# A change to a kernel

A Trainium2 kernel in raw Bass. Each change is traced through the code before it is run; then its result is given, and at the end why.

## The inputs

From the reference program:

~~~python
D_MODEL = 1024
BATCH = 1
SEQ = 256
DEPTH = 2
GRID_W = 64
NA_HEADS = 8
NA_HEAD_DIM = 64
NA_WIDTH = NA_HEADS * NA_HEAD_DIM
NA_ROWS = 8
NA_COLS = 16
Q_BLOCK_COLS = 16
KEY_BAND_COLS = Q_BLOCK_COLS + NA_COLS
N_COL_BLOCKS = GRID_W // Q_BLOCK_COLS
F_GROUPS = 4
F_GROUP_DIM = 128
F_WIDTH = F_GROUPS * F_GROUP_DIM
IN_COLS = 3 * NA_WIDTH + F_WIDTH + 2 * D_MODEL
D_FF = 2816
RMS_EPS = 1e-6
HEAD_DIM = 64
ROT_DIM = HEAD_DIM // 4
ROPE_THETA = 500000.0
NORM_EPS = 1e-6
Q_BLOCK = 128
SB_HEADS = 4
NSA_HEADS = 8
NSA_GROUPS = 2
NSA_HPG = NSA_HEADS // NSA_GROUPS
NSA_CMP_LEN = 32
NSA_CMP_STRIDE = 16
NSA_CMP_HIDDEN = 2 * HEAD_DIM
NSA_SEL_LEN = 64
NSA_SEL_N = 16
NSA_WINDOW = 512
NSA_FORCED_SCORE = 1.0e4
DSA_HEADS = 4
DSA_IDX_HEADS = 8
DSA_IDX_DIM = 32
DSA_IDX_ROT = DSA_IDX_DIM // 4
DSA_TOPK = 256
SB_W = SB_HEADS * HEAD_DIM
NSA_QW = NSA_HEADS * HEAD_DIM
NSA_KVW = NSA_GROUPS * HEAD_DIM
DSA_QW = DSA_HEADS * HEAD_DIM
D_IN = sum(IN_WIDTHS)
def setup_inputs(seed=0):
    out = dict(first_inputs(seed))
    for name, value in second_inputs(seed + 1).items():
        if name != "x":
            out[name + "_2"] = value
    return out
def setup_inputs(seed=0):
    import zlib
    import numpy as np
    out = dict(_drawn_inputs(seed))
    spreads = {}
    factors = {'ffn1_norm_2': 3.031,
     'nsa_q_norm_2': 8.0,
     'nsa_k_norm_2': 8.0,
     'dsa_q_norm_2': 8.0,
     'dsa_k_norm_2': 8.0,
     'ffn2_norm_2': 4.496}
    for name, (base, spread) in spreads.items():
        noise = np.random.default_rng([zlib.crc32(name.encode()), seed]).standard_normal(out[name].shape)
        drawn = base * np.exp(spread * noise) if base else spread * noise
        out[name] = jnp.asarray(drawn.astype(out[name].dtype))
    for name, factor in factors.items():
        out[name] = (out[name] * factor).astype(out[name].dtype)
    return out
~~~

## The kernel

This version passes the check below. Parts that the changes do not touch are left out, as marked.

~~~python
from contextlib import ExitStack
import numpy as np
from concourse import mybir
F32 = mybir.dt.float32
F32R = mybir.dt.float32r
ACT = mybir.ActivationFunctionType
ALU = mybir.AluOpType
AX = mybir.AxisListType
P = 128
D = 1024
KD = D // P
T = 256
TT = T // P
DFF = 2816
FC = DFF // P
LAYERS = 2
HALF = 512
CH = 1024
SLOT = 3 * CH
EPS = 1e-6
MASKED = -1.0e30
# ... lines 22 to 26 left out
SCALE = DH ** -0.5
PAIRS = NA_HEADS // 2
MIX1_SLOTS = 16
SB_HEADS, NSA_HEADS, NSA_GROUPS, DSA_HEADS = 4, 8, 2, 4
IDX_HEADS, IDX_DIM, TOPK = 8, 32, 64
# ... lines 32 to 35 left out
class Stream:
    def __init__(self, nc, sb, sem, dram):
        self.nc, self.dram = nc, dram
        self.raw = [sb("w_raw_front", [P, 2, 2 * CH], F32), sb("w_raw_back", [P, 2, CH], F32)]
        self.hi = [sb("w_hi_front", [P, 2, 2 * CH], F32R), sb("w_hi_back", [P, 2, CH], F32R)]
        self.lo = [sb("w_lo_front", [P, 2, 2 * CH], F32R), sb("w_lo_back", [P, 2, CH], F32R)]
        self.loaded = [[sem(f"w_{part}_loaded{i}") for i in range(2)] for part in ("front", "back")]
        self.hi_done = [sem("w_front_hi"), sem("w_back_hi")]
        self.split = [sem("w_front_split"), sem("w_back_split")]
        self.used = [sem("w_front_used"), sem("w_back_used")]
    def load(self, sp, part, slot, parity):
        sp.wait_ge(self.split[part], slot + 1)
        at = slice(0, 2 * CH) if part == 0 else slice(2 * CH, SLOT)
# ... lines 49 to 55 left out
    def round_hi(self, act, part, base, slot):
        parity = slot % 2
        act.wait_ge(self.loaded[part][parity], 8 * (base + slot - parity) + 16)
        act.wait_ge(self.used[part], (base + slot) * (2 - part) + 2 - part)
        self.nc.scalar.copy(self.hi[part][:, parity], self.raw[part][:, parity]).then_inc(
            self.hi_done[part], 1)
    def round_half(self, act, base, slot, c, done):
        parity = slot % 2
        act.wait_ge(self.loaded[0][parity], 8 * (base + slot - parity) + 16)
        act.wait_ge(self.used[0], (base + slot) * 2 + 2)
        at = slice(c * CH, (c + 1) * CH)
        self.nc.scalar.copy(self.hi[0][:, parity, at], self.raw[0][:, parity, at]).then_inc(done, 1)
# ... lines 68 to 70 left out
    def rest(self, eng, part, slot, parity):
        eng.wait_ge(self.hi_done[part], slot + 1)
        eng.wait_ge(self.split[part], slot + 2)
        eng.tensor_tensor(
            self.lo[part][:, parity], self.raw[part][:, parity],
            self.hi[part][:, parity].bitcast(F32), ALU.subtract).then_inc(self.split[part], 1)
    def rest_half(self, eng, slot, parity, c, came, count, done):
        eng.wait_ge(came, count)
        eng.wait_ge(self.split[0], slot + 2)
        at = slice(c * CH, (c + 1) * CH)
# ... lines 81 to 99 stand in the diff
    def chunk(self, pe, base, slot, c):
        part = c // 2
        if c != 1:
            pe.wait_ge(self.split[part], base + slot + 3)
        return self.parts(slot, c)
    def parts(self, slot, c):
        part = c // 2
        at = slice((c % 2) * CH, (c % 2) * CH + CH)
# ... lines 108 to 110 left out
    def wait_taken(self, eng, base, slot, c):
        if c == 2:
            eng.wait_ge(self.used[1], base + slot + 3)
        else:
            eng.wait_ge(self.used[0], (base + slot) * 2 + 4 + c + 1)
# ... lines 116 to 122 left out
        self.sem = {name: sem(prefix + name) for name in totals}
        self.totals = totals
        self.made = {name: 0 for name in totals}
    def inc(self, instruction, name):
        self.made[name] += 1
        instruction.then_inc(self.sem[name], 1)
    def need(self, eng, layer, name, k):
        eng.wait_ge(self.sem[name], layer * self.totals[name] + k)
    def after(self, eng, name):
        eng.wait_ge(self.sem[name], self.made[name])
# ... lines 133 to 141 left out
def shared_state(nc, sb, ps, sem):
# ... lines 143 to 147 left out
    s.ones = sb("ones", [P, P], F32)
    s.rms = sb("rms", [P, 2 * TT], F32)
    s.rcol = sb("inv_rms", [P, 2 * TT], F32)
    s.rbc = sb("inv_rms_rows", [P, T], F32)
    s.scrap = sb("scrap", [P, 2], F32)
    with ExitStack() as own:
        s.xlh = own.enter_context(nc.sbuf_tensor("xt_lo_hi", [P, KD, 2, T], F32R))
    s.over = sb("gate_store", [P, KD, 2, T], F32)
    s.xl, s.xh = s.xlh[:, :, 0], s.xlh[:, :, 1]
    s.xn = sb("xn_lo_hi", [P, KD, 2, T], F32R)
# ... lines 158 to 164 stand in the diff
        s.hl = own.enter_context(nc.sbuf_tensor("hidden_lo", [P, 2, T], F32R))
    s.over_h = sb("turned_store", [P, 2, 4, P], F32)
    s.ident = sb("identity", [P, P], F32)
    s.pj = [ps(f"ps_proj{i}", [P, HALF], F32) for i in range(2)]
    s.py = [ps(f"ps_y{i}", [P, HALF], F32) for i in range(4)]
    s.pa = [ps(f"ps_aux{i}", [P, HALF], F32) for i in range(2)]
    s.x_ready = sem("x_ready")
    s.y_bank = sem("y_bank")
    s.sq_ready = sem("sq_ready")
    s.sums_ready = sem("sums_ready")
# ... lines 175 to 181 stand in the diff
    s.rescaled = sem("rescaled")
# ... lines 183 to 185 left out
    s.half_split = sem("half_split")
# ... lines 187 to 195 left out
def spread_count(n):
    return n + 1 + (n > X2)
SUMS = ((0, 1), (1, 2), (2, 4), (4, 6), (6, 8))
SUM_OF = (0, 1, 2, 2, 3, 3, 4, 4)
NS = len(SUMS)
def y_region(s, c0, c1):
    at = (c0 % 2) * T
# ... lines 203 to 206 left out
def squares(s, n, p):
    s.nc.scalar.wait_ge(s.x_ready, NS * n + SUM_OF[2 * p + 1] + 1)
    s.nc.scalar.activation(s.squares[:, p], s.x[:, 2 * p:2 * p + 2].rearrange("p k t -> p (k t)"),
                           ACT.Square).then_inc(s.sq_ready, 1)
def root(s, n):
    nc, act = s.nc, s.nc.scalar
    act.wait_ge(s.ms_done, n + 1)
    if n == X2:
        for j, bias in ((0, s.eps[:, 0:1]), (1, s.eps_square)):
            for i in range(TT):
                last = nc.scalar.activation(s.rms[:, (1 - j) * TT + i:(1 - j) * TT + i + 1],
                                            s.py[2 * i][:, j:j + 1], ACT.Sqrt, bias=bias,
                                            scale=1.0 / D)
        last.then_inc(s.rms_ready, 1)
# ... lines 221 to 238 stand in the diff
    act.wait_ge(s.rows_done, spread_count(n) + 1)
    s.nc.scalar.copy(s.first_rows, s.py[3][:, 0:T]).then_inc(s.rbc_ready, 1)
def joint_gains(s):
# ... lines 242 to 245 left out
    nc.vector.tensor_tensor(s.joint_weights[:, :, 1], s.fgain[:], s.fgain[:],
                            ALU.mult).then_inc(s.joint_ready, 1)
    dve.wait_ge(s.joint_ready, 1)
    nc.vector.tensor_scalar(s.joint_weights[:, :, 1], s.joint_weights[:, :, 1], EPS, None, ALU.add)
    nc.vector.tensor_tensor(s.gains[X2], s.fgain[:], s.par2_all[:, 0, 0:KD],
                            ALU.mult).then_inc(s.joint_ready, 1)
# ... lines 252 to 257 left out
def lead_scalar(s, w, base, slot0, n):
# ... lines 259 to 269 left out
    for k in range(KD):
        act.wait_ge(s.x_ready, NS * n + SUM_OF[k] + 1)
        nc.scalar.activation(s.xh[:, k], s.x[:, k], ACT.Copy,
                             scale=g[:, k:k + 1]).then_inc(s.xh_ready, 1)
        if k % 2 == 1:
            squares(s, n, k // 2)
def first_scalar(s, w):
# ... lines 277 to 299 stand in the diff
    c0, c1 = SUMS[j]
# ... lines 301 to 305 left out
    s.nc.vector.scalar_tensor_tensor(xs, y_region(s, c0, c1), factor, xs, ALU.mult,
                                     ALU.add).then_inc(s.x_ready, 1)
def enter(s, w, n, came):
    nc, dve = s.nc, s.nc.vector
    g = s.gains[n]
    def add(j):
# ... lines 312 to 314 left out
    def low(k):
        dve.wait_ge(s.xh_ready, KD * n + k + 1)
        nc.vector.scalar_tensor_tensor(s.xl[:, k], s.x[:, k], g[:, k:k + 1],
                                       s.xh[:, k].bitcast(F32), ALU.mult, ALU.subtract).then_inc(
            s.xl_ready, 1)
# ... lines 320 to 330 left out
def first_enter(s, w):
    nc, dve = s.nc, s.nc.vector
    g = s.gains[0]
    def low(k):
        dve.wait_ge(s.xh_ready, k + 1)
        nc.vector.scalar_tensor_tensor(s.xl[:, k], s.x[:, k], g[:, k:k + 1],
                                       s.xh[:, k].bitcast(F32), ALU.mult, ALU.subtract).then_inc(
            s.xl_ready, 1)
    dve.wait_ge(s.x_came[0], 16)
# ... lines 340 to 357 stand in the diff
        dve.wait_ge(s.sq_ready, KD // 2 * n + p + 1)
        if p > 1:
            dve.wait_ge(s.sums_ready, 4 * n + p - 1)
        nc.vector.tensor_tensor(s.squares[:, 0], s.squares[:, 0], s.squares[:, p],
                                ALU.add).then_inc(s.sums_ready, 1)
    dve.wait_ge(s.sums_ready, 4 * n + 3)
    nc.vector.tensor_tensor(s.squares[:, 0, 0:T], s.squares[:, 0, 0:T], s.squares[:, 0, T:2 * T],
                            ALU.add).then_inc(s.sums_ready, 1)
def inverse(s, n):
    s.nc.vector.wait_ge(s.rms_ready, n + 1)
    width = 2 * TT if n == X2 else TT
    s.nc.vector.reciprocal(s.rcol[:, 0:width], s.rms[:, 0:width]).then_inc(s.rcol_ready, 1)
def inverse_rows(s, n):
    s.nc.vector.wait_ge(s.rows_done, spread_count(n))
    s.nc.vector.tensor_copy(s.rbc[:], s.py[1][:, 0:T]).then_inc(s.rbc_ready, 1)
def mean_squares(s, n):
    nc, pe = s.nc, s.nc.tensor
    pe.wait_ge(s.sums_ready, 4 * n + 4)
    for i in range(TT):
        last = nc.tensor.matmul(s.py[0][:, i:i + 1], s.squares[:, 0, i * P:(i + 1) * P],
                                s.ones[:, 0:1])
    last.then_inc(s.ms_done, 1)
JOINT_AT = {3: (0,), 4: (1,), 5: (2, 3)}
def joint_squares(s, n, p):
    nc, pe = s.nc, s.nc.tensor
    pe.wait_ge(s.sq_ready, KD // 2 * n + p + 1)
    for kk in range(2):
        k = 2 * p + kk
        for i in range(TT):
            at = kk * T + i * P
            last = nc.tensor.matmul(s.py[2 * i][:, 0:2], s.squares[:, p, at:at + P],
# ... lines 389 to 400 stand in the diff
    nc = s.nc
    hi, lo = part
    cols = slice(k * P, (k + 1) * P)
    def by_hi():
        return nc.tensor.matmul(bank[:], hi[:, cols], s.xlh[:, k].rearrange("p j t -> p (j t)"),
                                start=k == 0, stop=k == KD - 1)
    if k == 0:
        by_hi()
    last = nc.tensor.matmul(bank[:, 0:T], lo[:, cols], s.xh[:, k], start=False, stop=False)
    if k > 0:
        last = by_hi()
    return last
def by_high(s, bank, part, k):
    nc = s.nc
    hi, lo = part
# ... lines 416 to 418 left out
def by_low(s, bank, part, k):
    hi, _ = part
# ... lines 421 to 423 left out
    gate, bank = w.parts(slot, 0), s.pj[slot % 2]
# ... lines 425 to 430 left out
        last = s.nc.tensor.matmul(bank[:, 0:T], gate[1][:, k * P:(k + 1) * P], s.xh[:, k],
                                  start=False, stop=k == KD - 1)
    w.taken(last, 0)
    part, bank = w.parts(slot, 1), s.pa[slot % 2]
    for k in range(KD):
        last = by_both(s, bank, part, k)
    w.taken(last, 1)
def ffn_first(s, w, base, slot0, n):
    pe = s.nc.tensor
    gate0, up0 = w.chunk(pe, base, slot0, 0), w.chunk(pe, base, slot0, 1)
    gate1, up1 = w.parts(slot0 + 1, 0), w.parts(slot0 + 1, 1)
# ... lines 442 to 444 left out
        for bank, part in three:
# ... lines 446 to 450 left out
        for bank, part in three:
# ... lines 452 to 454 left out
    for k in range(2, KD):
        wait_x(s, n, k)
        last_gate = by_both(s, s.pj[0], gate0, k)
        last_up = by_both(s, s.pa[0], up0, k)
        last = by_both(s, s.pj[1], gate1, k)
# ... lines 460 to 469 left out
    pe.wait_ge(w.split[0], base + slot0 + 4)
    for k in range(KD):
        last = by_both(s, s.pa[1], up1, k)
        if k == 0:
            spread_rows(s, n)
# ... lines 475 to 507 stand in the diff
    hi, lo = w.chunk(pe, base, slot, 2)
    pe.wait_ge(s.h_ready, h_count)
    par = slot % 2
    for c in range(KD):
        cols = slice(c * P, (c + 1) * P)
        last = product(nc, y_region(s, c, c + 1), (hi[:, cols], lo[:, cols]),
                       (s.hh[:, par], s.hl[:, par]), False, stop and c % 2 == 1)
# ... lines 515 to 518 left out
def ffn_first_down(s, w, base, slot, h_count, n):
    nc, pe = s.nc, s.nc.tensor
    hi, lo = w.parts(slot, 2)
    par, rows = slot % 2, spread_count(n)
# ... lines 523 to 537 left out
        last = nc.tensor.matmul(y_region(s, c, c + 1), lo[:, c * P:(c + 1) * P], s.hh[:, par],
                                start=False, stop=False)
# ... lines 540 to 552 left out
def ffn_scalar(s, w, base, slot0, n, f):
# ... lines 554 to 557 left out
        at = s.act[:, slot % 2]
        nc.scalar.activation(at, at, ACT.Silu).then_inc(s.silu_done, 1)
    if n == 0:
        first_scalar(s, w)
# ... lines 562 to 570 stand in the diff
        first_norm_rows(s, n)
    w.round_hi(act, 1, base, slot0 + 1)
# ... lines 573 to 577 left out
def ffn_vector(s, w, base, slot0, n, f, came):
# ... lines 579 to 599 left out
    def hidden(before, k):
        p, done = k % 2, c0 + before + k + 1
# ... lines 602 to 606 left out
        nc.vector.tensor_copy(s.hh[:, p], s.hid[:, p]).then_inc(s.hh_done, 1)
        dve.wait_ge(s.hh_done, done)
        nc.vector.tensor_tensor(s.hl[:, p], s.hid[:, p], s.hh[:, p].bitcast(F32),
                                ALU.subtract).then_inc(s.h_ready, 1)
# ... lines 611 to 614 left out
    def step(before, k):
        add_gate(before, k)
        scale_gate(before, k, s.rbc[:])
        back(before, k)
        add_up(before, k)
        scale_up(before, k, s.rbc[:])
# ... lines 621 to 630 stand in the diff
        def second_half():
            w.rest_half(nc.vector, slot1, 1, 1, w.hi_done[0], slot1 + 1, w.split[0])
# ... lines 633 to 670 left out
def normed_vector(s, mark, g, n, between=None):
# ... lines 672 to 681 left out
    def low(p):
        dve.wait_ge(mark.sem["xn_hi"], mark.made["xn_ready"] + 1)
        mark.inc(nc.vector.tensor_tensor(s.nl[:, 2 * p:2 * p + 2], s.scaled[p % 2][:],
                                         s.nh[:, 2 * p:2 * p + 2].bitcast(F32), ALU.subtract),
                 "xn_ready")
# ... lines 687 to 694 left out
def normed_scalar(s, mark, layer, p0=0, p1=KD // 2):
# ... lines 696 to 724 left out
    m.gate = s.over
    m.bias = sb("m1_rel_bias", [P, TT, NA_HEADS, T], F32)
    m.sc = sb("m1_scores", [P, 2, 2, T], F32)
# ... lines 728 to 734 left out
def project(s, w, base, slot0, q, out, xn=None):
    hi, lo = w.chunk(s.nc.tensor, base, slot0 + q // 3, q % 3)
# ... lines 737 to 741 left out
        last = product(s.nc, out, (hi[:, cols], lo[:, cols]), (s.nh[:, k], s.nl[:, k]),
                       k == 0, k == KD - 1)
    w.taken(last, q % 3)
def wide_part(s, w, base, slot0, q0, j, banks, xh, xl, n=None):
    q = q0 + j
    hi, lo = w.chunk(s.nc.tensor, base, slot0 + q // 3, q % 3)
# ... lines 748 to 756 left out
def project_wide(s, w, base, slot0, q0, banks, xn=None):
# ... lines 758 to 767 left out
        hi, lo = w.chunk(pe, base, slot0 + q // 3, q % 3)
# ... lines 769 to 816 left out
        pair, i = divmod(job, TT)
# ... lines 818 to 824 left out
    def gate(idx):
        if idx >= 2:
            need("gate_ready", idx - 1)
        project(s, w, base, slot0, Q_GATE + idx, s.pj[idx % 2][:, 0:T])
# ... lines 829 to 839 left out
        pair, b = job // TT, job % 2
# ... lines 841 to 854 left out
        hi, lo = w.chunk(pe, base, slot0 + q // 3, q % 3)
# ... lines 856 to 888 left out
def mix1_scalar(s, m, mark, w, base, slot0, n, layer):
# ... lines 890 to 895 left out
    lead_scalar(s, w, base, slot0, n)
    w.feed(act, base, slot0 + 1)
    root(s, n)
    w.wait_taken(act, base, slot0 + (Q_V + 3) // 3, (Q_V + 3) % 3)
    for i in range(TT):
        mark.inc(nc.scalar.activation(m.v[:, i], s.pj[i][:], ACT.Copy, scale=s.rcol[:, i:i + 1]),
                 "v_ready")
    w.round_hi(act, 1, base, slot0 + 2)
    normed_scalar(s, mark, layer, 0, 2)
    w.round_hi(act, 0, base, slot0 + 3)
# ... lines 906 to 908 left out
    for i in range(TT):
        mark.inc(nc.scalar.activation(m.u[:, i], s.py[2 + i][:], ACT.Copy,
                                      scale=s.rcol[:, i:i + 1]), "u_ready")
# ... lines 912 to 921 left out
    def gate(idx):
        q = Q_GATE + idx
        feed(q)
        w.wait_taken(act, base, slot0 + q // 3, q % 3)
        mark.inc(nc.scalar.copy(m.gate[:, idx // 2, idx % 2], s.pj[idx % 2][:, 0:T]), "gate_ready")
# ... lines 927 to 965 left out
def mix1_vector(s, m, mark, w, base, slot0, n, layer):
# ... lines 967 to 990 left out
    for g in range(F_GROUPS):
        need("dft2_done", g + 1)
        mark.inc(nc.vector.tensor_copy(m.fh[:, g], s.pa[g % 2][:, 0:T]), "dft_hi")
# ... lines 994 to 1000 stand in the diff
            pair, i = divmod(job, TT)
# ... lines 1002 to 1012 left out
        if job >= 2:
            done, i = job - 1, (job - 2) % TT
# ... lines 1015 to 1029 left out
    def low(part, slot):
        w.rest(nc.vector, part, base + slot0 + slot, slot % 2)
# ... lines 1032 to 1051 left out
        for part, slot in MERGE1_LOWS.get(c, ()):
# ... lines 1053 to 1062 left out
P2_SBQ, P2_WIDE, P2_CMP, P2_REST, P2_G0, P2_Y = 0, 4, 20, 24, 26, 50
P2_GATE = list(range(P2_G0, P2_Y))
# ... lines 1065 to 1074 left out
REPLACED = -3.0e38
NSA_JOBS = [(p, i, br) for p in range(NSA_HEADS // 2) for i in range(TT) for br in (1, 2)]
DSA_JOBS = [(p, i, 3) for p in range(DSA_HEADS // 2) for i in range(TT)]
JOBS = NSA_JOBS + DSA_JOBS
# ... lines 1079 to 1084 left out
TURN_LAG, PV_LAG = 2, 3
MERGE2_CASTS = {0: (1, 18), 1: (0, 19), 3: (1, 19), 4: (0, 20), 5: (1, 20), 6: (0, 21), 7: (1, 21)}
# ... lines 1087 to 1097 stand in the diff
    iq_turned=1, iqd_ready=1, k_turned=1, q_turned=1, k_ready=1, kc_dup=1, iqT_done=1, ikT_done=1,
    iqT_ready=1, ikT_ready=1, qT_done=3, qT_ready=3, kT_done=3, kT_ready=3, kcT_done=1,
    kcT_ready=1, vbd_ready=1, gate_exp=1, gate_sig=1, idx_done=2, relu_ready=8, acc_ready=16,
    dbias_ready=2, cs_done=1, cs_ready=1, cexp_ready=1, cp_ready=1, pcT_done=1, pcT_ready=1,
# ... lines 1102 to 1105 left out
def mix2_state(sb, s):
# ... lines 1107 to 1110 left out
    sq = sb("m2_sb_qT", [P, 2, T], F32)
    sk = sb("m2_sb_kT", [P, 2, T], F32)
    sw = sb("m2_weights", [P, 2, HALF], F32)
    sc = sb("m2_scores", [P, 2, HALF], F32)
# ... lines 1115 to 1117 left out
    m.par = sb("m2_params", [P, PAR2], F32)
    m.sq = sq
    m.sk = sk
    m.zv = zv
    m.sc = sc
# ... lines 1123 to 1140 left out
    m.gate = ([s.squares[:].rearrange("p i d -> p (i d)")[:, g * T:] for g in range(8)]
             + [s.over[:].rearrange("p k j t -> p (k j t)")[:, g * T:] for g in range(16)])
    m.part = s.act[:, 0]
# ... lines 1144 to 1154 left out
    m.acc = sw[:, 0].rearrange("p (i t) -> p i t", i=TT)
    m.work = sw[:, 1].rearrange("p (i t) -> p i t", i=TT)
    m.scs = (sc[:, 0], sc[:, 1], zv[:, 0])
    m.dbias = s.act
    m.m8 = sb("m2_top8", [P, 8], F32)
# ... lines 1160 to 1169 left out
    m.causal = sb("m2_causal", [P, TT, T], F32)
# ... lines 1171 to 1182 left out
    def gate(g):
        if g < 2:
            need("dm_ready", 3 + g)
        else:
            need("gate_ready", g - 1)
        if g == 0:
            need("ikT_ready", 1)
        project(s, w, base, slot0, P2_GATE[g], s.pj[g % 2][:, 0:T])
# ... lines 1191 to 1204 left out
        sp, bank = m.sw[:, h % 2], s.pj[h % 2]
# ... lines 1206 to 1220 left out
        hi, lo = part
# ... lines 1222 to 1241 left out
        last = raw_part(k0, k, s.pa[0])
# ... lines 1243 to 1296 left out
        last = nc.tensor.transpose(s.pj[0][:, i * P:(i + 1) * P],
                                   m.ikdup[:, i].rearrange("p e d -> p (e d)"), s.ident[:])
# ... lines 1299 to 1310 left out
        hi, lo = w.chunk(pe, base, slot0 + q // 3, q % 3)
# ... lines 1312 to 1328 left out
        kw = (i + 1) * P
# ... lines 1330 to 1359 left out
    for c3, bank in enumerate((3, 0, 1)):
# ... lines 1361 to 1382 left out
    for step in range(len(JOBS) + PV_LAG):
# ... lines 1384 to 1403 left out
        if step in GATE_AT:
# ... lines 1405 to 1443 left out
        hi, lo = w.chunk(pe, base, slot0 + q // 3, q % 3)
# ... lines 1445 to 1454 left out
def mix2_scalar(s, m, mark, w, base, slot0, n, layer):
# ... lines 1456 to 1459 left out
    def chunk(q, wait=True):
        while fed[0] <= q:
            if fed[0] % 3 == 0:
                w.round_hi(act, 1, base, slot0 + fed[0] // 3 + 1)
            elif fed[0] % 3 == 2:
                w.round_hi(act, 0, base, slot0 + fed[0] // 3 + 2)
            fed[0] += 1
        if wait:
            w.wait_taken(act, base, slot0 + q // 3, q % 3)
    def gate(g):
        chunk(P2_GATE[g])
        mark.inc(nc.scalar.copy(m.gate[g][:, 0:T], s.pj[g % 2][:, 0:T]), "gate_ready")
# ... lines 1472 to 1503 left out
    w.round_hi(act, 1, base, slot0 + 2)
    normed_scalar(s, mark, layer)
    w.round_hi(act, 0, base, slot0 + 3)
    fetch_table(s, n, ACT.Exp, 2)
    wide(0, [m.zv[:, i] for i in range(TT)])
    chunk(P2_WIDE + 4, False)
    sb_softplus(0)
    wide(1, [m.zi[:, i] for i in range(TT)])
    chunk(P2_WIDE + 8, False)
# ... lines 1513 to 1517 left out
    need("wide_ready", 6)
    squares_of(NSA_HEADS, NG)
    sb_softplus(2)
# ... lines 1521 to 1528 stand in the diff
    need("iqT_done", 1)
    mark.inc(nc.scalar.copy(m.iqT[:].rearrange("p a t -> p (a t)"), s.pa[0][:]), "iqT_ready")
# ... lines 1531 to 1549 left out
    for b in range(3):
# ... lines 1551 to 1553 left out
        for e in range(2):
            rows = slice(e * DH, (e + 1) * DH)
            j0, j1 = max(2 * b - 1 + e, 0), min(2 * b + 1 + e, NKV)
            at = (j0 + 1 - e - 2 * b) * T
# ... lines 1558 to 1568 stand in the diff
        need("gate_ready", 3 * c + 3)
# ... lines 1570 to 1572 left out
    for step in range(len(JOBS) + TURN_LAG):
# ... lines 1574 to 1582 left out
        if step < len(JOBS):
            b, kw = step % 2, (JOBS[step][1] + 1) * P
# ... lines 1585 to 1593 left out
        if step in GATE_AT:
# ... lines 1595 to 1605 left out
def mix2_vector(s, m, mark, w, base, slot0, n, layer):
# ... lines 1607 to 1609 left out
    def step(ins):
        mark.inc(ins, "vec_step")
        mark.after(dve, "vec_step")
    def after(name):
        mark.after(dve, name)
    def low(part, slot):
        w.rest(nc.vector, part, base + slot0 + slot, slot % 2)
# ... lines 1617 to 1622 left out
    w.rest_half(nc.vector, slot1, 1, 1, w.hi_done[0], slot1 + 1, w.split[0])
    inverse_rows(s, n)
# ... lines 1625 to 1632 stand in the diff
        mark.inc(nc.vector.tensor_tensor(m.sk[:, j], s.pa[j][:, 0:T], s.rbc[:], ALU.mult),
                 "sk_ready")
# ... lines 1635 to 1639 left out
    if layer == 0:
        nc.vector.tensor_reduce(m.fold[:], s.ident[:].rearrange("p (r c) -> p c r", c=2 * CB), AX.X,
                                ALU.add).then_inc(s.fold_made, 1)
# ... lines 1643 to 1652 left out
            mark.inc(nc.vector.scalar_tensor_tensor(a, z, -1.0, z, ALU.mult, ALU.max), "abs_ready")
# ... lines 1654 to 1701 left out
    low(0, 4)
    softplus(0)
# ... lines 1704 to 1710 stand in the diff
        n_heads = 4 if at == KD_AT else 1
        k = m.par[:, at:at + n_heads * DH].rearrange("p (g f) -> p g f", f=DH)[:, :, ROT:DH]
        last = nc.vector.tensor_tensor(
            k, k, g.rearrange("p (g f) -> p g f", g=1)[:, :, ROT:DH].to_broadcast(
                [P, n_heads, DH - ROT]), ALU.mult)
# ... lines 1716 to 1749 left out
    low(1, 6)
    low(0, 7)
# ... lines 1752 to 1762 stand in the diff
    need("silu_exp", 1)
    step(nc.vector.tensor_scalar(m.sig, m.sig, 1.0, None, ALU.add))
# ... lines 1765 to 1773 left out
    def accumulate(i, h):
        kw = (i + 1) * P
        acc, wh = m.acc[:, i, 0:kw], m.iws[:, i, h:h + 1]
        cq, e = divmod(h, 4)
        need("relu_ready", 4 * i + e + 1)
        at = cq * kw + (0 if i else e % 2 * T)
# ... lines 1780 to 1819 left out
    for e in range(2):
        rows = slice(e * DH, (e + 1) * DH)
# ... lines 1822 to 1829 stand in the diff
    step(nc.vector.tensor_tensor(
# ... lines 1831 to 1840 left out
    def compressed():
# ... lines 1842 to 1845 left out
        after("gate_sig")
        g0 = m.gsig[:].rearrange("p i (h r) -> p i h r", r=3)[:, :, :, 0]
# ... lines 1848 to 1870 stand in the diff
            job = step_at
            p, i, br = JOBS[job]
            b, kw = job % 2, (i + 1) * P
# ... lines 1874 to 1878 left out
            bias = (m.dbias if br == 3 else m.causal)[:, i, 0:kw]
# ... lines 1880 to 1903 left out
        if step_at > PV_LAG and LAST_JOB[job_group(step_at - PV_LAG - 1)] == step_at - PV_LAG - 1:
# ... lines 1905 to 1909 left out
            after("o_hi")
            mark.inc(nc.vector.tensor_tensor(m.ol[at], s.pa[g % 2][:, 0:P], m.oh[at].bitcast(F32),
# ... lines 1912 to 1919 stand in the diff
            w.rest(nc.vector, 0, base + slot0 + FRONT_AT[step_at], FRONT_AT[step_at] % 2)
    def low(part, slot):
        w.rest(nc.vector, part, base + slot0 + slot, slot % 2)
# ... lines 1923 to 1942 left out
        for part, slot in MERGE2_LOWS.get(c, ()):
# ... lines 1944 to 1958 left out
X2 = 3 * LAYERS
HALF_AT = {n: k for k, n in enumerate(
    [n for n in range(X2) if n % 3 != 1] + [X2 + n for n in range(3 * LAYERS)])}
def build(nc, a):
    with ExitStack() as ctx:
        def sb(name, shape, dt):
            return ctx.enter_context(nc.sbuf_tensor(name, shape, dt))
        def ps(name, shape, dt):
            return ctx.enter_context(nc.psum_tensor(name, shape, dt))
        def sem(name):
            return ctx.enter_context(nc.semaphore(name))
        w = Stream(nc, sb, sem, a["stream"])
        s = shared_state(nc, sb, ps, sem)
        s.par1_all = sb("params1_all", [P, LAYERS, PAR1], F32)
        s.par2_all = sb("params2_all", [P, LAYERS, PAR], F32)
# ... lines 1974 to 1981 stand in the diff
        inputs_loaded, s.consts_loaded = sem("inputs_loaded"), sem("consts_loaded")
        s.ready, stored = sem("consts_made"), sem("stored")
        mark1, mark2 = Marks(sem, "m1_", MIX1_TOTALS), Marks(sem, "m2_", MIX2_TOTALS)
        with ExitStack() as own:
# ... lines 1986 to 1998 stand in the diff
        consts2 = ((m2.causal, "causal"), (m2.sbmask, "sbmask"), (m2.tri, "tri"),
# ... lines 2000 to 2028 stand in the diff
                sp.dma_start(a["out"][:, c0:c1], s.x[:, c0:c1]).then_inc(stored, 16)
            sp.wait_ge(stored, 16 * NS)
        @block.gpsimd
# ... lines 2032 to 2038 stand in the diff
            for diagonals in (m2.kbd, m2.kcbd):
                last = nc.gpsimd.memset(diagonals[:], 0.0)
# ... lines 2041 to 2049 stand in the diff
                base, n, f = layer * SLOTS1, 3 * layer, 2 * layer
                ffn_scalar(s, w, base, 0, n, f)
# ... lines 2052 to 2059 left out
        def _(dve):
# ... lines 2061 to 2104 left out
    gate, up, down = columns(w_in[:, :DFF]), columns(w_in[:, DFF:]), row_chunks(w_out)
# ... lines 2106 to 2168 left out
        causal=tiles(mask(t[None, :] <= t[:, None])),
# ... lines 2170 to 2191 left out
    for n, chunk in enumerate(chunks):
# ... lines 2193 to 2196 left out
        params1=np.stack([np.concatenate(
            [per_partition(x[k][l]) for k in ("ffn1_norm", "mix_norm", "ffn2_norm")]
            + [per_partition(x["mix_gate_bias"][l, j]) for j in range(2)], axis=1)
            for l in range(LAYERS)], axis=1),
# ... lines 2201 to 2217 left out
~~~

## The check

Each version is built for the chip and then run in the instruction-level simulator with its race detector on. The run must end, and the outputs must be finite and agree with the reference within bounds. A version can fail by a data race, a semaphore race, a deadlock, NaN or inf, wrong values, a read of memory that it has not written, or a refusal by the build. The simulator fills memory that was never written with NaN and refuses most reads of bytes that still belong to an earlier tile. The race detector takes semaphore waits and drains, with what follows from them, as order. Queue order serves between TensorE's matmuls and transposes, except in the row-tile case below; on another engine it does not order a compute instruction's write after an earlier compute instruction's read, whatever the distance. It also counts as data races, when nothing orders them, two engines on one PSUM bank and 32-partition quadrant, reads included; two matmuls from different row tiles of one tiling mode into one bank and quadrant; and two Pool instructions in which different Q7 cores both read or both write the same 16 partitions, the cores being counted from each operand's start partition. A wait on an engine's compute instruction covers its earlier compute instructions. Most reads of SBUF or PSUM bytes last written under another tensor's name are refused, padding included.

## Change 1, to the kernel above

~~~diff
--- before.py
+++ after.py
@@ -81,19 +81,19 @@
         eng.tensor_tensor(
             self.lo[0][:, parity, at], self.raw[0][:, parity, at],
             self.hi[0][:, parity, at].bitcast(F32), ALU.subtract).then_inc(done, 1)
-    def first_load(self, sp, c, came):
-        at = slice(c * CH, (c + 1) * CH)
+    def first_load(self, sp, piece, came):
+        at = slice(piece * HALF, (piece + 1) * HALF)
         sp.dma_start(self.raw[0][:, 0, at], self.dram[0][:, at]).then_inc(came, 16)
-    def hi_half(self, act, parity, c, came, count, done):
-        act.wait_ge(came, count)
-        at = slice(c * CH, (c + 1) * CH)
-        self.nc.scalar.copy(self.hi[0][:, parity, at], self.raw[0][:, parity, at]).then_inc(done, 1)
-    def lo_half(self, dve, parity, c, came, count, done):
+    def first_hi(self, act, piece, came, done):
+        act.wait_ge(came, 16)
+        at = slice(piece * HALF, (piece + 1) * HALF)
+        self.nc.scalar.copy(self.hi[0][:, 0, at], self.raw[0][:, 0, at]).then_inc(done, 1)
+    def first_lo(self, dve, piece, came, count, done):
         dve.wait_ge(came, count)
-        at = slice(c * CH, (c + 1) * CH)
+        at = slice(piece * HALF, (piece + 1) * HALF)
         dve.tensor_tensor(
-            self.lo[0][:, parity, at], self.raw[0][:, parity, at],
-            self.hi[0][:, parity, at].bitcast(F32), ALU.subtract).then_inc(done, 1)
+            self.lo[0][:, 0, at], self.raw[0][:, 0, at],
+            self.hi[0][:, 0, at].bitcast(F32), ALU.subtract).then_inc(done, 1)
     def split_pair(self, dve, base, slot):
         self.rest(dve, 0, base + slot + 1, (slot + 1) % 2)
         self.rest(dve, 1, base + slot, slot % 2)
@@ -158,7 +158,6 @@
     s.nl, s.nh = s.xn[:, :, 0], s.xn[:, :, 1]
     s.act = sb("silu_gate", [P, 2, T], F32)
     s.hid = sb("hidden", [P, 2, T], F32)
-    s.diag = s.hid[:, 1]
     s.scaled = (s.act, s.hid)
     with ExitStack() as own:
         s.hh = own.enter_context(nc.sbuf_tensor("hidden_hi", [P, 2, T], F32R))
@@ -175,7 +174,6 @@
     s.ms_done = sem("ms_done")
     s.rms_ready = sem("rms_ready")
     s.rcol_ready = sem("rcol_ready")
-    s.diag_ready = sem("diag_ready")
     s.rows_done = sem("rows_done")
     s.rbc_ready = sem("rbc_ready")
     s.joint_ready = sem("joint_ready")
@@ -221,18 +219,6 @@
     else:
         nc.scalar.activation(s.rms[:, 0:TT], s.py[0][:, 0:TT], ACT.Sqrt, bias=s.eps[:, 0:1],
                              scale=1.0 / D).then_inc(s.rms_ready, 1)
-    act.wait_ge(s.rcol_ready, n + 1)
-    for i in range(TT):
-        last = nc.scalar.activation(s.diag[:, i * P:(i + 1) * P], s.ident[:], ACT.Copy,
-                                    scale=s.rcol[:, i:i + 1])
-    last.then_inc(s.diag_ready, 1)
-def first_norm_diagonal(s, n):
-    act = s.nc.scalar
-    act.wait_ge(s.rcol_ready, n + 1)
-    for i in range(TT):
-        last = s.nc.scalar.activation(s.first_diag[:, i * P:(i + 1) * P], s.ident[:], ACT.Copy,
-                                      scale=s.rcol[:, TT + i:TT + i + 1])
-    last.then_inc(s.diag_ready, 1)
 def first_norm_rows(s, n):
     act = s.nc.scalar
     act.wait_ge(s.rbc_ready, spread_count(n))
@@ -277,23 +263,26 @@
     nc, act = s.nc, s.nc.scalar
     g = s.gains[0]
     def xh(k):
-        act.wait_ge(s.x_ready, SUM_OF[k] + 1)
+        act.wait_ge(s.x_came[k // 2], 16)
         nc.scalar.activation(s.xh[:, k], s.x[:, k], ACT.Copy,
                              scale=g[:, k:k + 1]).then_inc(s.xh_ready, 1)
     fetch_table(s, 0, ACT.Sqrt, 1)
     xh(0)
     xh(1)
-    w.hi_half(act, 0, 0, s.gate0_came, 16, s.gate0_hi)
+    w.first_hi(act, 0, s.lead_came[0], s.lead_hi)
     xh(2)
     xh(3)
-    w.hi_half(act, 0, 1, w.loaded[0][0], 16, w.hi_done[0])
-    for k in range(4, KD):
-        xh(k)
+    w.first_hi(act, 2, s.lead_came[1], s.lead_hi)
+    w.first_hi(act, 1, s.lead_came[2], s.lead_hi)
+    xh(4)
+    xh(5)
+    w.first_hi(act, 3, w.loaded[0][0], w.hi_done[0])
+    xh(6)
+    xh(7)
+    w.round_half(act, 0, 1, 0, s.half_hi)
     for p in range(KD // 2):
         squares(s, 0, p)
-    w.round_half(act, 0, 1, 0, s.half_hi)
     w.round_half(act, 0, 1, 1, w.hi_done[0])
-    w.round_hi(act, 1, 0, 0)
     root(s, 0)
 def residual(s, w, n, j, came):
     base, slot, c, factor = came
@@ -340,18 +329,22 @@
     dve.sem_inc(s.x_ready, 2)
     low(0)
     low(1)
+    w.first_lo(nc.vector, 0, s.lead_hi, 1, s.lead_lo)
     dve.wait_ge(s.x_came[1], 16)
     dve.sem_inc(s.x_ready, 1)
-    w.lo_half(nc.vector, 0, 0, s.gate0_hi, 1, s.gate0_lo)
     low(2)
     low(3)
+    w.first_lo(nc.vector, 2, s.lead_hi, 2, s.lead_lo)
+    w.first_lo(nc.vector, 1, s.lead_hi, 3, s.lead_lo)
     dve.wait_ge(s.x_came[2], 16)
     dve.sem_inc(s.x_ready, 1)
-    dve.wait_ge(s.x_came[3], 32)
+    low(4)
+    low(5)
+    w.first_lo(nc.vector, 3, w.hi_done[0], 1, w.split[0])
+    dve.wait_ge(s.x_came[3], 16)
     dve.sem_inc(s.x_ready, 1)
-    w.lo_half(nc.vector, 0, 1, w.hi_done[0], 1, w.split[0])
-    for k in range(4, KD):
-        low(k)
+    low(6)
+    low(7)
 def add_squares(s, n):
     nc, dve = s.nc, s.nc.vector
     for p in range(1, KD // 2):
@@ -389,12 +382,18 @@
                                     s.joint_weights[:, k], start=k == 0, stop=k == KD - 1)
     if p == KD // 2 - 1:
         last.then_inc(s.ms_done, 1)
+def column_rows(s, bank, first):
+    for i in range(TT):
+        last = s.nc.tensor.matmul(
+            bank[:, i * P:(i + 1) * P],
+            s.rcol[:, first + i:first + i + 1].to_broadcast([P, P]), s.ident[:])
+    last.then_inc(s.rows_done, 1)
 def spread_rows(s, n):
-    s.nc.tensor.wait_ge(s.diag_ready, spread_count(n))
-    s.nc.tensor.matmul(s.py[1][:, 0:T], s.ones[:], s.diag).then_inc(s.rows_done, 1)
+    s.nc.tensor.wait_ge(s.rcol_ready, n + 1)
+    column_rows(s, s.py[1], 0)
 def spread_first(s, n):
-    s.nc.tensor.wait_ge(s.diag_ready, spread_count(n) + 1)
-    s.nc.tensor.matmul(s.py[3][:, 0:T], s.ones[:], s.first_diag).then_inc(s.rows_done, 1)
+    s.nc.tensor.wait_ge(s.rcol_ready, n + 1)
+    column_rows(s, s.py[3], TT)
 def wait_x(s, n, k):
     s.nc.tensor.wait_ge(s.xl_ready, KD * n + k + 1)
 def by_both(s, bank, part, k):
@@ -475,33 +474,58 @@
         if k == 1 and n == X2:
             spread_first(s, n)
     w.taken(last, 1)
+WARM = 14
 def ffn_start(s, w):
     pe = s.nc.tensor
     gate0, up0 = w.parts(0, 0), w.parts(0, 1)
     gate1, up1 = w.parts(1, 0), w.parts(1, 1)
-    pe.wait_ge(s.gate0_lo, 1)
+    def high(bank, part, k):
+        s.nc.tensor.matmul(bank[:], part[0][:, k * P:(k + 1) * P],
+                           s.xlh[:, k].rearrange("p j t -> p (j t)"), start=k == 0, stop=False)
+    def low(bank, part, k):
+        return s.nc.tensor.matmul(bank[:, 0:T], part[1][:, k * P:(k + 1) * P], s.xh[:, k],
+                                  start=False, stop=k == KD - 1)
+    for _ in range(WARM):
+        s.nc.tensor.matmul(s.py[3][:, 0:P], s.ones[:], s.ones[:])
+    pe.wait_ge(s.lead_hi, 1)
     for k in range(2):
         wait_x(s, 0, k)
+        high(s.pj[0], gate0, k)
+    pe.wait_ge(s.lead_lo, 1)
+    for k in range(2):
+        low(s.pj[0], gate0, k)
+    for k in range(2, 4):
+        wait_x(s, 0, k)
         by_both(s, s.pj[0], gate0, k)
-    pe.wait_ge(w.split[0], 3)
-    for k in range(2):
+    pe.wait_ge(s.lead_lo, 2)
+    for k in range(4):
         by_both(s, s.pa[0], up0, k)
-    for k in range(2, KD):
-        wait_x(s, 0, k)
-        last_gate = by_both(s, s.pj[0], gate0, k)
-        last_up = by_both(s, s.pa[0], up0, k)
+    pe.wait_ge(s.lead_lo, 3)
+    for pair in (4, 6):
+        for k in (pair, pair + 1):
+            wait_x(s, 0, k)
+            last_gate = by_both(s, s.pj[0], gate0, k)
+        pe.wait_ge(w.split[0], 3)
+        for k in (pair, pair + 1):
+            last_up = by_both(s, s.pa[0], up0, k)
     w.taken(last_gate, 0)
     w.taken(last_up, 1)
-    mean_squares(s, 0)
+    pe.wait_ge(s.half_hi, HALF_AT[0] + 1)
+    for k in range(KD):
+        high(s.pj[1], gate1, k)
     pe.wait_ge(s.half_split, HALF_AT[0] + 1)
     for k in range(KD):
-        last = by_both(s, s.pj[1], gate1, k)
+        last = low(s.pj[1], gate1, k)
     w.taken(last, 0)
+    mean_squares(s, 0)
+    pe.wait_ge(w.hi_done[0], 2)
+    for k in range(KD):
+        high(s.pa[1], up1, k)
+    pe.wait_ge(s.ident_came, 16)
+    spread_rows(s, 0)
     pe.wait_ge(w.split[0], 4)
     for k in range(KD):
-        last = by_both(s, s.pa[1], up1, k)
-        if k == 1:
-            spread_rows(s, 0)
+        last = low(s.pa[1], up1, k)
     w.taken(last, 1)
 def ffn_down(s, w, base, slot, h_count, stop=False):
     nc, pe = s.nc, s.nc.tensor
@@ -562,9 +586,9 @@
     else:
         lead_scalar(s, w, base, slot0, n)
         root(s, n)
-    if n == X2:
-        first_norm_diagonal(s, n)
     fetch_table(s, n, ACT.Silu, 2)
+    if n == 0:
+        w.round_hi(act, 1, base, slot0)
     silu(0, slot0)
     w.round_hi(act, 0, base, slot0 + 2)
     if n == X2:
@@ -621,10 +645,10 @@
         hidden(before, k)
     if n == 0:
         first_enter(s, w)
+        w.rest_half(nc.vector, 1, 1, 0, s.half_hi, 1, s.half_split)
         add_squares(s, n)
-        w.rest_half(nc.vector, 1, 1, 0, s.half_hi, 1, s.half_split)
+        w.rest_half(nc.vector, 1, 1, 1, w.hi_done[0], 2, w.split[0])
         inverse(s, n)
-        w.rest_half(nc.vector, 1, 1, 1, w.hi_done[0], 2, w.split[0])
     else:
         slot1 = base + slot0 + 1
         w.rest_half(nc.vector, slot1, 1, 0, s.half_hi, HALF_AT[n] + 1, s.half_split)
@@ -994,7 +1018,7 @@
         need("dft_hi", g + 1)
         mark.inc(nc.vector.tensor_tensor(m.fl[:, g], s.pa[g % 2][:, 0:T],
                                          m.fh[:, g].bitcast(F32), ALU.subtract), "dft_ready")
-    dve.wait_ge(s.bias_loaded, 16 * layer + 16)
+    dve.wait_ge(s.mixer_loaded, 16 * layer + 16)
     for job in range(JOBS1 + 2):
         b = job % 2
         if job < JOBS1:
@@ -1087,11 +1111,12 @@
 MERGE2_LOWS = {2: ((1, 18),), 3: ((0, 19),), 6: ((1, 19), (0, 20))}
 MERGED_LOWS = {1: 0, 2: 1, 5: 2, 7: 3}
 PCT_AT = 3
+SORTED = 2
 BACK_AT = {0: 10, **{step + 1: P2_GATE[g] // 3 + 1 for step, g in GATE_AT.items()
                      if P2_GATE[g] % 3 == 2}}
 FRONT_AT = {step + 1: slot + 1 for step, slot in BACK_AT.items()}
 MIX2_TOTALS = dict(
-    sq_ready=2, sk_ready=2, wide_ready=10, z_done=4, zm_ready=4, abs_ready=4, e_ready=4,
+    sk_ready=2, wide_ready=10, z_done=4, zm_ready=4, abs_ready=4, e_ready=4,
     l_ready=4, sp_ready=4, d_done=4, dm_ready=4, w_ready=4, osb_done=2, osb_hi=2, osb_ready=2,
     xg_done=1, xb_ready=1, gate_ready=24, hid_ready=2,
     part_ready=1, sum_done=1, silu_exp=1, cmp2_done=1, kc_raw=1, square_ready=4, ms_ready=2, root_ready=2, vec_step=64,
@@ -1521,8 +1546,8 @@
     chunk(P2_WIDE + 12, False)
     wide(3, [m.zn[:, i, 0:HALF] for i in range(TT)])
     need("wide_ready", 8)
+    chunk(P2_CMP, False)
     squares_of(0, NSA_HEADS)
-    chunk(P2_CMP, False)
     sb_weights(2)
     w.wait_taken(act, base, slot0 + (P2_CMP + 3) // 3, (P2_CMP + 3) % 3)
     mark.inc(nc.scalar.copy(m.part, s.pa[1][:, 0:T]), "part_ready")
@@ -1558,11 +1583,13 @@
             last = nc.scalar.copy(m.kbd[rows, j0:j1, e], s.py[b][rows, at:at + (j1 - j0) * T]
                                   .rearrange("p (a t) -> p a t", a=j1 - j0))
         mark.inc(last, "kT_ready")
-    gate(3)
+    w.wait_taken(act, base, slot0 + P2_GATE[3] // 3, P2_GATE[3] % 3)
+    mark.inc(nc.scalar.copy(m.gate[3][:, 0:T], s.pj[1][:, 0:T]), "gate_ready")
     for c3, bank in enumerate((3, 0, 1)):
         need("qT_done", c3 + 1)
         mark.inc(nc.scalar.copy(m.qT[:, 2 * c3:2 * c3 + 2].rearrange("p a t -> p (a t)"),
                                 s.py[bank][:]), "qT_ready")
+    chunk(P2_GATE[3], False)
     need("cs_ready", 1)
     mark.inc(nc.scalar.activation(m.cs[:], m.cs[:], ACT.Exp), "cexp_ready")
     def sigmoids(c):
@@ -1625,8 +1652,8 @@
     dve.wait_ge(s.rbc_ready, spread_count(n))
     for j in range(2):
         w.wait_taken(dve, base, slot0, j)
-        mark.inc(nc.vector.scalar_tensor_tensor(m.sq[:, j], s.pj[j][:, 0:T], SCALE, s.rbc[:],
-                                                ALU.mult, ALU.mult), "sq_ready")
+        nc.vector.scalar_tensor_tensor(m.sq[:, j], s.pj[j][:, 0:T], SCALE, s.rbc[:],
+                                       ALU.mult, ALU.mult)
     w.rest(nc.vector, 1, base + slot0 + 1, 1)
     for j, slot, c in ((1, 1, 0), (0, 0, 2)):
         w.wait_taken(dve, base, slot0 + slot, c)
@@ -1704,7 +1731,7 @@
     low(1, 4)
     low(0, 5)
     tails(0)
-    dve.wait_ge(s.par2_loaded, 16 * layer + 16)
+    dve.wait_ge(s.mixer_loaded, 16 * (LAYERS + layer) + 16)
     gq, gdq = m.par[:, 0:DH], m.par[:, NQ_W:NQ_W + DH]
     keys, last_key = KD_AT + 4 * DH, KD_AT + 5 * DH
     for at, g in ((KD_AT, gq), (keys, gdq), (last_key, gq)):
@@ -1752,11 +1779,11 @@
     low(1, 7)
     step(head_sums(NSA_HEADS, NG))
     tails(2)
+    low(0, 8)
     need("square_ready", 4)
     after("k_turned")
     step(gain(0, NSA_HEADS, ROT))
     turn(heads_of(0, NSA_HEADS), 8, table(m.rope, 0, 8), table(m.rope, 1, 8), "q_turned", m.turn)
-    low(0, 8)
     step(head_sums(0, NSA_HEADS))
     mark.inc(nc.vector.tensor_scalar(m.stat[:, 1], m.stat[:, 0], 1.0 / DH, EPS, ALU.mult, ALU.add),
              "ms_ready")
@@ -1822,8 +1849,27 @@
         last = nc.vector.tensor_copy(m.kcbd[rows, :, e],
                                      s.pa[1][rows, 0:2 * CB].rearrange("p (g c) -> p g c", c=CB))
     mark.inc(last, "kcT_ready")
+    def ordered():
+        dve.sem_inc(s.order, 1)
+    def sort_round(i, r):
+        kw = (i + 1) * P
+        acc, work, causal = m.acc[:, i, 0:kw], m.work[:, i, 0:kw], m.causal[:, i, 0:kw]
+        if r == 0:
+            after("acc_ready")
+            step(nc.vector.tensor_tensor(acc, acc, causal, ALU.add))
+        src = work if r else acc
+        ordered()
+        step(nc.vector.max(m.m8[:], src))
+        ordered()
+        step(nc.vector.match_replace(work, m.m8[:], src, REPLACED))
+        if r == TOPK // 8 - 1:
+            step(nc.vector.tensor_scalar(work, work, 0.5 * REPLACED, MASKED, ALU.is_gt, ALU.mult))
+            mark.inc(nc.vector.tensor_tensor(m.dbias[:, i, 0:kw], work, causal, ALU.add),
+                     "dbias_ready")
     for h in range(IDX_HEADS):
         accumulate(1, h)
+    for r in range(SORTED):
+        sort_round(0, r)
     need("cs_done", 1)
     cs = m.cs[:].rearrange("p i h c -> p (i h) c")
     q_of = qscale[:, :, 0:NSA_HEADS].rearrange("p i (h c) -> p i h c", c=1)
@@ -1848,23 +1894,6 @@
         mx = m.cmx[:, 1].rearrange("p (i h) -> p i h", i=TT)
         step(nc.vector.tensor_tensor(mx, mx, g0, ALU.mult))
         mark.inc(nc.vector.tensor_tensor(cs, cs, over_keys(m.cmx[:, 1]), ALU.mult), "cp_ready")
-    def ordered():
-        dve.sem_inc(s.order, 1)
-    def sort_round(i, r):
-        kw = (i + 1) * P
-        acc, work, causal = m.acc[:, i, 0:kw], m.work[:, i, 0:kw], m.causal[:, i, 0:kw]
-        if r == 0:
-            after("acc_ready")
-            step(nc.vector.tensor_tensor(acc, acc, causal, ALU.add))
-        src = work if r else acc
-        ordered()
-        step(nc.vector.max(m.m8[:], src))
-        ordered()
-        step(nc.vector.match_replace(work, m.m8[:], src, REPLACED))
-        if r == TOPK // 8 - 1:
-            step(nc.vector.tensor_scalar(work, work, 0.5 * REPLACED, MASKED, ALU.is_gt, ALU.mult))
-            mark.inc(nc.vector.tensor_tensor(m.dbias[:, i, 0:kw], work, causal, ALU.add),
-                     "dbias_ready")
     assert len(NSA_JOBS) == TT * (TOPK // 8)
     for step_at in range(len(JOBS) + PV_LAG + 1):
         if step_at < len(JOBS):
@@ -1912,8 +1941,8 @@
                                              ALU.subtract), "o_ready")
         if step_at == 0:
             compressed()
-        if step_at < len(NSA_JOBS):
-            sort_round(*divmod(step_at, TOPK // 8))
+        if step_at < len(NSA_JOBS) - SORTED:
+            sort_round(*divmod(step_at + SORTED, TOPK // 8))
         if step_at in BACK_AT:
             w.rest(nc.vector, 1, base + slot0 + BACK_AT[step_at], BACK_AT[step_at] % 2)
         if step_at in FRONT_AT:
@@ -1974,8 +2003,7 @@
         s.fgain = sb("final_gain", [P, KD], F32)
         s.gains = {n: (s.par1_all if n < X2 else s.par2_all)[
             :, n % X2 // 3, n % 3 * KD:(n % 3 + 1) * KD] for n in range(X2 + 3 * LAYERS)}
-        s.bias_loaded = sem("bias_loaded")
-        s.par2_loaded = sem("par2_loaded")
+        s.mixer_loaded = sem("mixer_loaded")
         s.order = sem("order")
         s.consts2_loaded, s.zeroed = sem("consts2_loaded"), sem("zeroed")
         s.fold_made = sem("fold_made")
@@ -1986,13 +2014,14 @@
             m1 = mix1_state(lambda name, shape, dt: own.enter_context(nc.sbuf_tensor(name, shape, dt)), s)
         with ExitStack() as own:
             m2 = mix2_state(lambda name, shape, dt: own.enter_context(nc.sbuf_tensor(name, shape, dt)), s)
-        s.first_diag, s.first_rows = m2.sc[:, 0, 0:T], m2.sc[:, 0, T:2 * T]
+        s.first_rows = m2.sc[:, 0, T:2 * T]
         s.gains[X2] = m2.sc[:, 1, 0:KD]
         s.joint_weights = m2.sc[:, 1, KD:3 * KD].rearrange("p (k j) -> p k j", j=2)
         s.eps_square = m2.sc[:, 1, 3 * KD:3 * KD + 1]
         s.x_came = [sem(f"x_came{j}") for j in range(KD // 2)]
-        s.gate0_came, s.gate0_hi, s.gate0_lo = (
-            sem("gate0_came"), sem("gate0_hi"), sem("gate0_lo"))
+        s.lead_came = [sem(f"lead_came{j}") for j in range(3)]
+        s.lead_hi, s.lead_lo = sem("lead_hi"), sem("lead_lo")
+        s.ident_came = sem("ident_came")
         s.half_hi = sem("half_hi")
         later_loads = ((m1.dft_t[:], a["dft_t"]), (m1.dft_c[:], a["dft_c"]),
                        (s.par2_all[:], a["gains2"]), (s.fgain[:], a["final_gain"]))
@@ -2000,29 +2029,31 @@
                    (m2.cmask, "cmask"), (m2.hmask, "hmask"), (m2.rope, "rope"),
                    (m2.ropei, "ropei"), (m2.ropec, "ropec"))
         block = ctx.enter_context(nc.Block())
+        def load_x(eng, j):
+            eng.dma_start(s.x[:, 2 * j:2 * j + 2], a["x"][:, 2 * j:2 * j + 2]).then_inc(
+                s.x_came[j], 16)
         @block.sync
         def _(sp):
-            for j in range(KD // 2):
-                sp.dma_start(s.x[:, 2 * j:2 * j + 2], a["x"][:, 2 * j:2 * j + 2]).then_inc(
-                    s.x_came[j], 16)
-                if j < 2:
-                    w.first_load(sp, j, (s.gate0_came, w.loaded[0][0])[j])
-            sp.dma_start(s.ident[:], a["ident"]).then_inc(s.x_came[KD // 2 - 1], 16)
+            load_x(sp, 0)
+            w.first_load(sp, 0, s.lead_came[0])
+            w.first_load(sp, 2, s.lead_came[1])
+            w.first_load(sp, 1, s.lead_came[2])
+            w.first_load(sp, 3, w.loaded[0][0])
             for layer in range(LAYERS):
                 base = layer * SLOTS1
                 w.load_slots(sp, base, FC)
                 sp.wait_ge(s.x_ready, NS * (3 * layer + 1))
-                sp.dma_start(m1.bias[:], a["rel_bias"][layer]).then_inc(s.bias_loaded, 16)
+                sp.dma_start(m1.bias[:], a["rel_bias"][layer]).then_inc(s.mixer_loaded, 16)
                 w.load_slots(sp, base + FC, MIX1_SLOTS + FC)
             w.load_slots(sp, SLOTS2_AT, FC)
             sp.wait_ge(s.x_ready, NS * (X2 + 1))
             for dest, name in consts2:
                 sp.dma_start(dest[:], a[name]).then_inc(s.consts2_loaded, 16)
-            sp.dma_start(m2.par[:], a["params2"][0]).then_inc(s.par2_loaded, 16)
+            sp.dma_start(m2.par[:], a["params2"][0]).then_inc(s.mixer_loaded, 16)
             for layer in range(LAYERS - 1):
                 w.load_slots(sp, layer * SLOTS2 + SLOTS2_AT + FC, SLOTS2)
                 sp.wait_ge(s.x_ready, NS * (X2 + 3 * layer + 4))
-                sp.dma_start(m2.par[:], a["params2"][layer + 1]).then_inc(s.par2_loaded, 16)
+                sp.dma_start(m2.par[:], a["params2"][layer + 1]).then_inc(s.mixer_loaded, 16)
             w.load_slots(sp, LAYERS * SLOTS2 + SLOTS2_AT - MIX2_SLOTS - FC, MIX2_SLOTS + FC)
             for j, (c0, c1) in enumerate(SUMS):
                 sp.wait_ge(s.x_ready, NS * (X2 + 3 * LAYERS) + j + 1)
@@ -2032,7 +2063,7 @@
         def _(pool):
             pool.sem_inc(w.split[0], 2)
             pool.sem_inc(w.split[1], 2)
-            pool.wait_ge(s.x_came[KD // 2 - 1], 32)
+            pool.wait_ge(s.x_came[KD // 2 - 1], 16)
             for dest, src in later_loads:
                 pool.dma_start(dest, src).then_inc(s.consts_loaded, 16)
             pool.wait_ge(s.x_ready, NS * (X2 + 1))
@@ -2041,9 +2072,12 @@
             last.then_inc(s.zeroed, 1)
         @block.scalar
         def _(act):
+            act.dma_start(s.par1_all[:], a["params1"]).then_inc(inputs_loaded, 16)
+            for j in range(1, KD // 2):
+                load_x(act, j)
+            act.dma_start(s.ident[:], a["ident"]).then_inc(s.ident_came, 16)
             act.wait_ge(s.table_in, 1)
             nc.scalar.activation(s.scrap[:, 0:1], s.scrap[:, 1:2], ACT.Sqrt).then_inc(s.table_in, 1)
-            act.dma_start(s.par1_all[:], a["params1"]).then_inc(inputs_loaded, 16)
             act.wait_ge(s.ready, 1)
             act.wait_ge(inputs_loaded, 16)
             for layer in range(LAYERS):
~~~

### Trace

1. Hunks in order.
 - Stream: `first_load/first_hi/first_lo` use 512-column pieces of `raw/hi/lo[0]`, parity 0.
 - `s.diag`, `diag_ready` and `first_norm_diagonal` go, and `root` loses its `rcol_ready` wait.
 - `first_scalar` and `first_enter` are reordered around `lead_came/lead_hi/lead_lo`.
 - `column_rows` spreads `rcol` through the identity into `py[1]`/`py[3]`.
 - `ffn_start` gains 14 warm matmuls into `py[3]` and splits the high and low products.
 - `round_hi(act, 1, base, slot0)` and the `rest_half` calls move.
 - `mixer_loaded` replaces two semaphores.
 - mix2: `sq_ready` goes; `chunk(P2_CMP)`, `low(0, 8)`, `gate(3)` and two sort rounds move.
 - Loads of x (pairs 1 to 3) and identity move to the ACT queue, and the params load already there moves earlier.

2. Pieces. `CH` is 1024 and `HALF` is 512, so pieces 0 and 1 are the gate's k 0..3 and 4..7, and 2 and 3 are the up part's. ACT order is 0, 2, 1 on `lead_hi` (1, 2, 3), then 3 on `hi_done[0]` (1). DVE uses the same order: `lead_lo` 1, 2, 3, then `split[0]` from 2 to 3. Each DMA has its own semaphore (`lead_came[0..2]`, `loaded[0][0]`), so no partial counts mix. The slot-2 front load waits for `split[0]` 3, which follows all DVE readers and, through their waits, all ACT readers.

3. PE in `ffn_start`. `lead_hi` 1 and `wait_x` 0, 1 precede `high` on piece 0. `lead_lo` 1 precedes its lows and k = 2, 3. `lead_lo` 2 precedes up k 0..3 (piece 2). `lead_lo` 3 precedes gate k 4..7 (piece 1). `split[0]` 3 precedes up k 4..7 (piece 3). The accumulation opens with `start=k == 0` only, on the whole 512-column bank, and every later product has `start=False`. The sums equal the old ones apart from order.

4. Could this opening deadlock? DVE's last piece needs `hi_done[0]` 1; ACT reaches it after `xh(5)`, which needs only `x_came[2]`. `squares(s, 0, 3)` needs `x_ready` 5, and DVE adds 2+1+1+1 = 5 without waiting for squares. `half_hi` 1 comes before squares on ACT, so `rest_half(... half_split)` before `add_squares` is met. PE needs `half_hi` 1, `half_split` 1, `sums_ready` 4, `hi_done[0]` 2, `rcol_ready` 1, `split[0]` 4. DVE produces `half_split`, sums, `split[0]` 4, then the inverse, which needs ACT's `root`, which needs `ms_done`, already issued before PE waits for `rcol_ready`. No cycle.

5. Moved back rounding: `round_hi(act, 1, base, slot0)` now follows `root` and the Silu fetch but precedes `silu(0, slot0)`. It needs the slot-0 back load and `used[1]` 1, neither depending on a Silu result. DVE's `rest(1, 0)` can wait for it without holding `root`, since `inverse` already ran.

6. x and identity. `xh` waits for `x_came[k // 2]` directly; DVE still waits for all four. The gains arrive through `inputs_loaded`, still awaited by ACT before `ffn_scalar`. PE waits `ident_came` 16 before its first identity use, later PE uses follow in program order, and DVE's fold follows `rows_done`, which carries that wait.

7. `column_rows`: the stationary operand is `rcol[:, i]` repeated over 128 columns, a step-0 free dimension with dim 0 still the partitions; the moving operand is the identity. Output [m, t] is `rcol[t]`, as the old ones-times-diagonal gave. Both operands are F32 in SBUF, the output 128 fp32 columns. The second matmul clears the bank's written bits but, per the Trainium skill on PSUM, not data. For n = 6, `spread_first` reads columns 2 and 3, from the same reciprocal over `2 * TT`, into `py[3]`. `rows_done` still rises by one per call.

8. Removed wait: does ACT read `rcol` without order? In `mix1_scalar`, `scale=s.rcol[:, i:i + 1]` after `root` used to lean on `act.wait_ge(s.rcol_ready, n + 1)`. What remains is `w.wait_taken(act, base, slot0 + (Q_V + 3) // 3, ...)`. That covers the DVE write if PE passed `spread_rows`, which waits `rcol_ready` n+1, before taking chunk `Q_V + 3`. The placement, apparently tied to `wide_part(..., n=None)`, is in left-out lines. No printed line shows a race, but this stays open.

9. Warm matmuls: `s.ones` is now read by PE before any wait printed in `ffn_start`; formerly `sums_ready` from DVE came first. ACT waits `s.ready` ("consts_made"). The PE block's opening and the memset of `ones` are left out, so this too cannot be settled here. The writes to `py[3]` precede any other engine's use of it; later PE writes follow on the same queue.

10. `mixer_loaded`: increments are 16, 32 (bias), 48, 64 (params). Waits are 16, 32 and `16 * (LAYERS + layer) + 16` = 48, 64. Bias 1 is issued after `x_ready` 20, past DVE's wait for 16. Params 0 follows 35, past the wait for 32; params 1 follows 50, past mix2's first layer. No wait can be filled by another load.

11. `sq_ready`: the two `m.sq` writes lose their increment, but the later `sk_ready` increments on DVE cover them, since a wait on a compute instruction covers earlier compute instructions of that engine. No remaining printed line names it. Seven semaphores go and seven come, so their number holds.

12. mix2 feeding. `chunk(P2_CMP, False)` processes fed 20: front 8. Front 8 overwrites slot 6's parity, whose q 18, 19 are consumed by `wide(3)`, already past. The load of slot 8 needs the split of slot 6, earlier on DVE than `low(0, 7)`. DVE's `low(0, 8)` before `need("square_ready", 4)` is met because ACT now rounds front 8 before `squares_of(0, NSA_HEADS)`.

13. Gate 3: q = 29, slot 9, c = 2, bank `pj[1]`; the explicit wait and copy match `gate(3)`. The deferred chunk rounds front 11, needed by DVE at `FRONT_AT` step 1; ACT issues it before `need("cs_ready", 1)`, so nothing waits in a ring.

14. Sort rounds (0,0) and (0,1) run after all `accumulate(1, h)`; round 0 waits `acc_ready`. The loop runs steps 0..13 on rounds 2..15: step 5 ends i = 0, step 13 ends i = 1. The jobs with `br == 3` start at step 16. The helper is defined before its first call, `step` waits after each instruction, and the `vec_step` total is unchanged. `dbias` lands in `s.act` two steps earlier; a printed user there is `m.part`, finished in the compression stage.

15. Weighing: counts, indices and wait chains that can be read all close. The riskiest new accesses are ACT's `rcol` read, covered if `wait_taken` follows `spread_rows`, and the warm read of `ones`; neither shows a printed failure. The forecast is a pass, with a data race as the main alternative.

Verdict before the run: it passes the check (chance of passing: 72 in 100).

### Result

The version failed with a data race.

~~~text
RaceCondition: Single-core race (core 0)
WRITE(inv_rms) without proper synchronization with prior op READ(inv_rms) which is Activation instruction #111, but this WRITE is only synchronized with Activation instructions through #110.
Prior Instruction I-551 : ACT Activation wait:S[w_front_used]>=51 out=[dt.float32@m1_v_set:[[1024, 128], [1, 512]]] in=[dt.float32@ps_proj0_set:[[512, 128], [1, 512]], 0, dt.float32@inv_rms_set:[[4, 128], [1, 1]], 0] func=ActivationFunctionType.Copy  update:S[m1_v_ready]++1
Current Instruction I-2919 : DVE Reciprocal wait:S[rms_ready]>=2 out=[dt.float32@inv_rms_set:[[4, 128], [1, 2]]] in=[dt.float32@rms_set:[[4, 128], [1, 2]]]  update:S[rcol_ready]++1
~~~

## Trying a fix

Step 8 found the unordered read: I-551, ACT's `m1_v` copy with `scale=s.rcol[:, i:i + 1]`, precedes I-2919, DVE's n = 1 reciprocal; `w_front_used` 51 does not cover it. The wait deleted from `root` was needed; restoring it for n % 3 == 1 also guards `m.u` and mix2's likely reads.

~~~diff
--- before.py
+++ after.py
@@ -220,4 +220,6 @@
         nc.scalar.activation(s.rms[:, 0:TT], s.py[0][:, 0:TT], ACT.Sqrt, bias=s.eps[:, 0:1],
                              scale=1.0 / D).then_inc(s.rms_ready, 1)
+    if n % 3 == 1:
+        act.wait_ge(s.rcol_ready, n + 1)
 def first_norm_rows(s, n):
     act = s.nc.scalar
~~~

In every mixer ACT now waits for `rcol_ready` n + 1 after giving `rms_ready` n + 1, so its column reads follow the reciprocal. The kernel before the change had this wait at the same place, and the printed DVE order before `inverse` in the mixers is unchanged, so a deadlock is unlikely. No count or space moves. The main risk is a second fault in the reordered mix2 parts, which the first race hid. Chance of passing: 77 in 100.

The patched version passed the check.

The pass confirms that the restored wait orders the reported read, and that no second fault shows; it was not run on a chip. The patch cures the fault by giving back the removed wait for the mixers. That mix2 needs it was a guess at left-out lines, not tested alone. "the printed DVE order before `inverse` in the mixers" claims too much: neither mixer's call of `inverse` is printed.

## Why change 1 failed

A wait orders a reader after a producer only if the count it waits for is raised by that producer, or by something ordered after it. Before the change `root` waited for `rcol_ready`, which DVE's `reciprocal` raises itself, before its last activations, so all later ACT reads of that `rcol` were protected. The wait that remained counts consumed weights: it shows that the projection is in its bank, not that the reciprocal is made.

A chip could be harmed too: the Trainium skill's architecture page says the engines run in parallel and synchronize only through semaphores.

The trace in hindsight. Step 8 stopped short. It found the exact pair and the deleted wait, then said that `wait_taken` "covers the DVE write if PE passed `spread_rows`". No printed line puts `spread_rows` before that chunk in mix1, and the message shows that the condition does not hold: the read came before the reciprocal. The forecast rested on an unseen placement, and the absence of a printed race was taken as safety. No printed line of `project` or `wide_part` waits for `rcol_ready`. The forecast should have followed that.

The trace looked for no such read in `mix2_scalar`, whose call of `root` and whose body of `wide` are not printed; the patched version waits there too.

Step 15 repeats the condition as if it were a cover. Its other open place, the warm read of `s.ones`, is not named by the message, and the patched version passes with it untouched. The counts in steps 2, 4, 10, 11 and 14 hold on recount.

To carry over. When a block is deleted together with its semaphore wait, list every later access on that engine that the wait also ordered, and for each look for a wait on the producer or on something ordered after it. A count that only shows that another operand was consumed does not replace it.
